# A change to a kernel

A Trainium2 kernel in Tile. Each change is traced through the code before it is run; then its result is given, and at the end why.

## The inputs

From the reference program:

~~~python
D_MODEL = 1024
BATCH = 1
SEQ = 256
DEPTH = 1
MEM_LEN = 256
NSA_HEADS = 8
NSA_GROUPS = 2
NSA_HPG = NSA_HEADS // NSA_GROUPS
NSA_DH = D_MODEL // 16
NSA_WIDTH = NSA_HEADS * NSA_DH
KV_WIDTH = NSA_GROUPS * NSA_DH
CMP_LEN = 32
CMP_STRIDE = 16
SEL_BLOCK = 64
SEL_TOP = 16
WINDOW = 512
NSA_QBLOCK = 64
CONV_WIDTH = D_MODEL // 2
CONV_K = 31
GLA_HEADS = 4
GLA_DK = D_MODEL // 16
GLA_DV = D_MODEL // 8
GLA_RANK = 16
GLA_TAU = 16.0
GLA_CHUNK = 64
REL_BUCKETS = 32
REL_MAX_DIST = 128
XA_HEADS = 4
XA_DH = D_MODEL // XA_HEADS
N_EXPERTS = 32
TOP_K = 4
D_EXPERT = D_MODEL
SWIGLU_ALPHA = 1.702
SWIGLU_LIMIT = 7.0
MOE_BLOCK = 128
N_BRANCH = 3
BRANCH_WIDTH = D_MODEL // 2
DEEPNORM_ALPHA = (2 * DEPTH) ** 0.25
DEEPNORM_BETA = (8 * DEPTH) ** -0.25
IN_SIZES = (NSA_WIDTH, 6 * KV_WIDTH, 3 * NSA_HEADS, 2 * CONV_WIDTH,
            GLA_HEADS * GLA_DK, GLA_HEADS * GLA_DK, GLA_HEADS * GLA_DV, GLA_RANK,
            GLA_HEADS * GLA_DV, N_BRANCH * D_MODEL)
~~~

The reference program's inputs, by name, type and shape:

~~~text
x: float32 [1, 256, 1024]
mem: float32 [1, 256, 1024]
rel_bias: float32 [32, 8]
w_in: float32 [1, 1024, 6952]
cmp_pe: float32 [1, 2, 32, 64]
cmp_w1: float32 [1, 2, 32, 64, 64]
cmp_b1: float32 [1, 2, 64]
cmp_w2: float32 [1, 2, 64, 64]
conv_w: float32 [1, 31, 512]
conv_b: float32 [1, 512]
conv_norm_g: float32 [1, 512]
conv_norm_b: float32 [1, 512]
gla_gate_w: float32 [1, 16, 256]
gla_gate_b: float32 [1, 256]
gla_norm_g: float32 [1, 128]
w_branch: float32 [1, 3, 512, 1024]
w_out: float32 [1, 1024, 1024]
xa_wq: float32 [1, 1024, 1024]
xa_wkv: float32 [1, 1024, 2048]
xa_wo: float32 [1, 1024, 1024]
router_w: float32 [1, 1024, 32]
router_b: float32 [1, 32]
expert_w_gu: float32 [1, 32, 1024, 2048]
expert_b_gu: float32 [1, 32, 2048]
expert_w_down: float32 [1, 32, 1024, 1024]
expert_b_down: float32 [1, 32, 1024]
norm_g: float32 [1, 3, 1024]
norm_b: float32 [1, 3, 1024]
~~~

## The kernel

This version passes the check below. Parts that the changes do not touch are left out, as marked.

~~~python
import math
from contextlib import ExitStack
import numpy as np
import concourse.bass as bass
import concourse.tile as tile
from concourse import mybir
import concourse._compat as _compat
def _warn_once_fixed(msg, *args, **kwargs):
    kwargs.pop("level", None)
_compat.warn_once_per_call_stack = _warn_once_fixed
_compat.log.warn_once_per_call_stack = _warn_once_fixed
try:
    bass.log.warn_once_per_call_stack = _warn_once_fixed
except Exception:
    pass
F32 = mybir.dt.float32
F32R = mybir.dt.float32r
I32 = mybir.dt.int32
U32 = mybir.dt.uint32
AF = mybir.ActivationFunctionType
ALU = mybir.AluOpType
AX = mybir.AxisListType
ENG = mybir.EngineType
PSUM = bass.MemoryType.PSUM
DRAM = bass.MemoryType.DRAM
P = 128
S = 256
D = 1024
E = 32
CAP = 64
ALPHA = 2.0 ** 0.25
NEG = -1.0e30
TAPS = 31
NCMP = 15
R0 = 6
RM = 12
class Front:
    def __init__(self, tc, I, dbg):
        self.tc, self.nc, self.I, self.dbg = tc, tc.nc, I, dbg
    def dump(self, name, ap):
        if self.dbg and name in self.dbg:
            self.nc.sync.dma_start(self.dbg[name], ap)
    def copy(self, out, in_, scale=1.0):
        self.nc.scalar.activation(out, in_, AF.Copy, scale=scale)
    def split(self, h, l, src):
        self.copy(h, src)
        self.nc.vector.tensor_sub(l, src, h.bitcast(F32))
    def transpose(self, out, in_):
        k = in_.shape[0]
        self.nc.tensor.transpose(out, in_, self.ident[0:k, 0:k])
    def bank(self):
        return self.ps_s.tile([P, 512], F32, name="s")
    def wslot(self, w, r0, c0, n, pair=False):
        t = self.ring.tile([P, 4, 512], F32, name="w")
        self.nc.sync.dma_start(t[:, :, :n], w[r0:r0 + 512, c0:c0 + n].rearrange("(j p) c -> p j c", p=P))
        h = self.wsp.tile([P, 4, 512], F32R, name="wh")
        l = self.wsp.tile([P, 4, 512], F32R, name="wl")
        if pair:
            for j in range(4):
                hv, lv = (a[:, j, :].rearrange("p (i g d) -> p i g d", i=4, g=2) for a in (h, l))
                self.split(hv, lv, t[:, j, :].rearrange("p (g i d) -> p i g d", g=2, i=4))
        else:
            self.split(h[:, :, :n], l[:, :, :n], t[:, :, :n])
        return h, l
    def project(self, w, c0, n, outs, x, nslots=2, pair=False):
        nc = self.nc
        xh, xl = x
        nb = 1 + max(o[0] for o in outs)
        banks = []
        for b in range(nb):
            bk = self.ps_b.tile([P, 512], F32, name="big")
            banks.append(bk)
        seen = set()
        for s in range(nslots):
            wh, wl = self.wslot(w, s * 512, c0, n, pair)
            for j in range(4):
                kt = s * 4 + j
                last = kt == nslots * 4 - 1
                for o in outs:
                    b, off = o[0], o[1]
                    if o[2] == 'T':
                        ops = ((o[3](wh, j), xh[:, kt, :]), (o[3](wh, j), xl[:, kt, :]), (o[3](wl, j), xh[:, kt, :]))
                        dst = banks[b][:, off:off + S]
                    else:
                        t = o[4]
                        ts = slice(t * P, t * P + P)
                        a, z = o[3]
                        ops = ((xh[:, kt, ts], wh[:, j, a:z]), (xh[:, kt, ts], wl[:, j, a:z]), (xl[:, kt, ts], wh[:, j, a:z]))
                        dst = banks[b][:, off:off + z - a]
                    for i, (l, r) in enumerate(ops):
                        nc.tensor.matmul(dst, l, r, start=(b not in seen), stop=(last and i == 2), skip_group_check=True)
                        seen.add(b)
        return banks
    @staticmethod
    def col(a):
        return lambda w, j: w[:, j, a:a + P]
    def projT(self, w, c0, x, nslots=2, pair=False):
        return self.project(w, c0, 512, [(m // 2, (m % 2) * S, 'T', self.col(m * P)) for m in range(4)], x, nslots, pair)
    def projN(self, w, c0, x, nslots=2):
        return self.project(w, c0, 512, [(t, 0, 'N', (0, 512), t) for t in range(2)], x, nslots)
    def to_T(self, pool, nat, nk, name, nbufs=None):
        h = pool.tile([P, nk, S], F32R, name=name + "h", bufs=nbufs)
        l = pool.tile([P, nk, S], F32R, name=name + "l", bufs=nbufs)
        for k2 in range(nk // 2):
            b = self.bank()
            for k in range(2):
                for t in range(2):
                    self.transpose(b[:, k * S + t * P:k * S + t * P + P],
                                   nat[:, t, (k2 * 2 + k) * P:(k2 * 2 + k) * P + P])
            v = b[:].rearrange("p (k t) -> p k t", k=2)
            self.split(h[:, 2 * k2:2 * k2 + 2, :], l[:, 2 * k2:2 * k2 + 2, :], v)
        return h, l
    def bcast_rows(self, dst, src):
        n = src.shape[-1]
        self.nc.scalar.dma_start(dst, bass.AP(tensor=src.tensor, offset=src.offset, ap=[[0, P], [1, n]]))
    def consts(self, cst):
        nc, I = self.nc, self.I
        self.ident = cst.tile([P, P], F32, name="ident")
        self.ones = cst.tile([P, P], F32, name="ones")
        nc.vector.memset(self.ones[:], 1.0)
        nc.gpsimd.affine_select(out=self.ident[:], in_=self.ones[:], pattern=[[-1, P]], compare_op=ALU.is_equal,
                                fill=0.0, base=0, channel_multiplier=1)
        self.nhalf = cst.tile([P, 8], F32, name="nhalf")
        nc.vector.memset(self.nhalf[:], -0.5)
    def rpow(self, pool, out, in_, eps, n):
        v = pool.tile([P, 8], F32, name="rp")
        self.nc.vector.tensor_scalar_add(v[:, :n], in_, eps)
        self.nc.gpsimd.tensor_tensor(out=out, in0=v[:, :n], in1=self.nhalf[:, :n], op=ALU.pow)
    def norm(self, pool, r, out, gb):
        nc = self.nc
        st = pool.tile([P, 2, 6], F32, name="st")
        for c in range(2):
            nc.vector.bn_stats(st[:, c, :], r[:, c * 512:c * 512 + 512])
        mv = pool.tile([P, 2], F32, name="mv")
        nc.vector.bn_aggr(mv[:], st[:])
        rs = pool.tile([P, 1], F32, name="rs")
        self.rpow(pool, rs[:], mv[:, 1:2], 1e-5, 1)
        nc.vector.tensor_scalar(out, r, mv[:, 0:1], rs[:, 0:1], op0=ALU.subtract, op1=ALU.mult)
        nc.vector.tensor_mul(out, out, gb[:, 0, :])
        nc.vector.tensor_add(out, out, gb[:, 1, :])
    def rel_table(self, pool):
        nc, I = self.nc, self.I
        rel = pool.tile([33, 8], F32, name="rel")
        nc.vector.memset(rel[:], NEG)
        nc.scalar.dma_start(rel[0:32, :], I['rel_bias'])
        oh = pool.tile([33, 512], F32, name="oh")
        nc.scalar.dma_start(oh[:], I['onehot'])
        q = pool.tile([P, 8, 512], F32, name="relq")
        for h in range(8):
            b = self.bank()
            nc.tensor.matmul(b[:], rel[:, h:h + 1].to_broadcast([33, P]), oh[:], start=True, stop=True)
            if h % 2:
                nc.vector.tensor_copy(q[:, h, :], b[:])
            else:
                self.copy(q[:, h, :], b[:])
        skew = self.dram.tile([P, 8, 512], F32, name="skew")
        nc.scalar.dma_start(skew[:], q[:])
        return skew
    def rel_wide(self, wide, skew):
        d = skew[:]
        self.nc.scalar.dma_start(wide[:], bass.AP(tensor=d.tensor, offset=d.offset + 127,
                                                  ap=[[8 * 512 - 1, P], [512, 8], [1, 384]]))
    def conv_in(self, pool):
        nc, I = self.nc, self.I
        w = I['w_in']
        rows = pool.tile([34, 512], F32, name="crow")
# ... lines 167 to 170 left out
        self.cp = cp = pool.tile([P, 4, 34], F32, name="cp")
# ... lines 172 to 175 left out
        u = pool.tile([P, 4, 30 + S], F32, name="cu")
        nc.vector.memset(u[:, :, 0:30], 0.0)
        sg = pool.tile([P, 4, S], F32, name="csg")
# ... lines 179 to 186 left out
    def conv_out(self, pool, opool):
        nc = self.nc
        u, cp = self.cu, self.cp
        y = pool.tile([P, 4, S], F32, name="cy")
# ... lines 191 to 195 left out
        omean = pool.tile([P, P], F32, name="omean")
# ... lines 197 to 201 left out
        sq = pool.tile([P, 4, S], F32, name="csg")
# ... lines 203 to 207 left out
        rs = pool.tile([P, 2], F32, name="crs")
# ... lines 209 to 215 left out
        sg = pool.tile([P, 4, S], F32, name="csg")
        nc.scalar.activation(sg[:], y[:], AF.Sigmoid)
        nc.vector.tensor_mul(y[:], y[:], sg[:])
        h = opool.tile([P, 4, S], F32R, name="boh")
        l = opool.tile([P, 4, S], F32R, name="bol")
        self.split(h[:], l[:], y[:])
        self.dump('conv', y[:])
        return h, l
    def gla_in(self, keep, pool):
        nc, I = self.nc, self.I
        w = I['w_in']
        self.gq = pool.tile([P, 2, S], F32, name="gq")
        self.gk = pool.tile([P, 2, S], F32, name="gk")
# ... lines 229 to 231 left out
        self.gv = pool.tile([P, 2, 512], F32, name="gv")
# ... lines 233 to 235 left out
        gg = pool.tile([P, P], F32, name="gg")
        self.bcast_rows(gg[:], I['gla_norm_g'])
        self.sgr = pool.tile([P, 2, 512], F32, name="sgr")
# ... lines 239 to 244 left out
    def misc_in(self, keep, pool):
        nc, I = self.nc, self.I
        w = I['w_in']
        mw = pool.tile([P, 8, 40], F32, name="mw")
        nc.scalar.dma_start(mw[:, :, 0:16], w[:, 3352:3368].rearrange("(j p) c -> p j c", p=P))
        nc.scalar.dma_start(mw[:, :, 16:40], w[:, 1280:1304].rearrange("(j p) c -> p j c", p=P))
        mh = pool.tile([P, 8, 40], F32R, name="mh")
        ml = pool.tile([P, 8, 40], F32R, name="ml")
# ... lines 253 to 262 left out
        ga = pool.tile([P, 2, 16], F32, name="ga")
        nc.vector.tensor_copy(ga[:], v[:, :, 0:16])
        self.ng = keep.tile([P, 2, 8, 3], F32, name="ng")
# ... lines 266 to 269 left out
        gaT = pool.tile([16, S], F32, name="gaT")
        nc.vector.tensor_copy(gaT[:], b[0:16, 0:S])
        gw = pool.tile([16, S], F32, name="gw")
# ... lines 273 to 276 left out
        z = pool.tile([P, 2, S], F32, name="gz")
        for m in range(2):
            nc.vector.tensor_scalar_add(z[:, m, :], b[:, m * S:m * S + S], self.rowc[:, m:m + 1])
        az = pool.tile([P, 2, S], F32, name="ge")
# ... lines 281 to 284 left out
        self.gB = pool.tile([P, 2, 2, P], F32, name="gB")
# ... lines 286 to 289 left out
    def gla(self, pool, opool):
        nc, I = self.nc, self.I
        lm = pool.tile([P, 6, P], I32, name="lm")
        nc.scalar.dma_start(lm[:], I['levels'])
        at = pool.tile([P, 2, 4, P], F32, name="gat")
        ax = pool.tile([P, 2, 2, P], F32, name="gax")
        nc.vector.memset(at[:], 0.0)
        B = self.gB[:].rearrange("p m t s -> p (m t s)")
        q = self.gq[:].rearrange("p m t -> p (m t)")
        k = self.gk[:].rearrange("p m t -> p (m t)")
        for lev in range(-1, 8):
            if lev < 0:
                L = R = None
            else:
# ... lines 304 to 306 left out
                dd = pool.tile([P, 512], F32, name="gd", bufs=2)
                xx = pool.tile([P, 512], F32, name="gx", bufs=3)
# ... lines 309 to 353 left out
        oc = pool.tile([P, 2, 512], F32, name="goc")
        for t in range(2):
# ... lines 356 to 362 left out
            ss = pool.tile([P, 4], F32, name="gss")
            junk = pool.tile([P, P], F32, name="junk")
# ... lines 365 to 367 left out
            rs = pool.tile([P, 4], F32, name="grs")
# ... lines 369 to 373 left out
        self.dump('gla', oc[:])
        return self.to_T(opool, oc, 4, "bo")
    def nsa_in(self, pool):
        nc, I = self.nc, self.I
        w = I['w_in']
        self.nq = pool.tile([P, 4, S], F32, name="nq")
# ... lines 380 to 382 left out
        pe = pool.tile([16, 2, P], F32, name="pe")
        for kv in range(2):
            nc.scalar.dma_start(pe[:, kv, :], I['cmp_pe'][kv].rearrange("(a b) d -> a (b d)", b=2))
        b = self.bank()
        for kv in range(2):
            self.transpose(b[:, kv * 16:kv * 16 + 16], pe[:, kv, :])
        peT = pool.tile([P, 2, 16], F32, name="peT")
        nc.vector.tensor_copy(peT[:], b[:, 0:32].rearrange("p (a l) -> p a l", a=2))
        b = self.project(w, 512, 512, [(0, 0, 'T', self.col(0)), (0, S, 'T', self.col(P)), (1, 0, 'T', self.col(2 * P)),
                                       (1, S, 'N', (384, 512), 0), (1, S + P, 'N', (384, 512), 1)], self.x)
        self.nk = pool.tile([P, 2, S], F32, name="nk")
        self.nv = pool.tile([P, 2, 2, P], F32, name="nv")
        blk = pool.tile([P, 2, 16, 2, NCMP], F32, name="blk")
        for kv in range(2):
            for g in range(2):
                for lp in range(2):
                    src = b[0][g * 64:g * 64 + 64, kv * S + lp:kv * S + lp + 1]
                    src = bass.AP(tensor=src.tensor, offset=src.offset, ap=[src.ap[0], [2, 16], [16, NCMP]])
                    rr = slice(lp * 64, lp * 64 + 64)
                    nc.vector.tensor_add(blk[rr, kv, :, g, :], src, peT[rr, kv, :, None].to_broadcast([64, 16, NCMP]))
        self.copy(self.nk[:, 0, :], b[1][:, 0:S])
        self.copy(self.nv[:, 0], b[1][:, S:].rearrange("p (t c) -> p t c", t=2))
# ... lines 405 to 407 left out
        w1 = self.ring.tile([P, 2, 16, 64], F32, name="w")
        for kv in range(2):
            nc.sync.dma_start(w1[:, kv], I['cmp_w1'][kv].rearrange("(a b) d e -> (b d) a e", b=2))
        w2 = pool.tile([P, 64], F32, name="cw2")
        nc.scalar.dma_start(w2[:], I['cmp_w2'].rearrange("k d e -> (k d) e"))
        b = self.bank()
        for kv in range(2):
            for a in range(16):
                nc.tensor.matmul(b[kv * 64:kv * 64 + 64, 0:30], w1[:, kv, a, :], blk[:, kv, a].rearrange("p g c -> p (g c)"),
                                 start=(a == 0), stop=(a == 15), skip_group_check=True)
        y = pool.tile([P, 30], F32, name="cmy")
        nc.vector.tensor_scalar_add(y[:], b[:, 0:30], self.rowc[:, 2:3])
        t2 = pool.tile([P, 30], F32, name="cmt")
# ... lines 421 to 433 left out
        self.kc = pool.tile([P, NCMP], F32, name="kc")
        nc.vector.tensor_copy(self.kc[:], b[:, 0:NCMP])
        self.vc = pool.tile([NCMP, P], F32, name="vc")
        nc.vector.tensor_copy(self.vc[:], b2[0:NCMP, 0:P])
    def nsa(self, pool, opool, wide):
        nc = self.nc
        oa = pool.tile([P, 2, 512], F32, name="noa")
        for t in range(2):
            ts = slice(t * P, t * P + P)
            for br in range(3):
                acc = self.bank()
                sums = pool.tile([P, 8], F32, name="nsum")
                for g in range(2):
# ... lines 447 to 451 left out
                    s = pool.tile([P, 4, 16] if br == 0 else [P, 4, S], F32, name="nsc" if br == 0 else "ns", bufs=3)
# ... lines 453 to 462 left out
                    mx = pool.tile([P, 4], F32, name="nmx")
# ... lines 464 to 470 left out
                    for j in range(1 if br == 0 else t + 1):
# ... lines 472 to 475 left out
                        pt = pool.tile([P, 4, P], F32, name="npt", bufs=3)
# ... lines 477 to 486 left out
                cf = pool.tile([P, 8], F32, name="ncf")
# ... lines 488 to 496 left out
                else:
                    tmp = pool.tile([P, 8, 64], F32, name="ntmp")
                    nc.vector.tensor_mul(tmp[:], av, cb)
                    nc.vector.tensor_add(ov, ov, tmp[:])
        self.dump('nsa', oa[:])
        return self.to_T(opool, oa, 4, "bo")
    def merge(self, pool, merged, br, o, first, last, mh, ml):
        nc, I = self.nc, self.I
        for half in range(2):
            g = pool.tile([P, 4, S], F32, name="mg")
# ... lines 507 to 510 left out
            for i in range(2):
# ... lines 512 to 516 left out
                else:
                    nc.vector.tensor_mul(gi, gi, v)
                    nc.vector.tensor_add(merged[:, ms, :], merged[:, ms, :], gi)
                if last:
                    self.split(mh[:, ms, :], ml[:, ms, :], merged[:, ms, :])
    def out_norm(self, pool, w, o, res, out, gb):
# ... lines 523 to 525 left out
        for c in range(4):
            bk = self.ps_b.tile([P, 512], F32, name="big")
# ... lines 528 to 543 left out
    def mem_kv(self, pool, kT, v):
        nc, I = self.nc, self.I
        mem = self.ring.tile([P, 2, D], F32, name="w")
# ... lines 547 to 556 left out
    def xattn(self, pool, x1, kT, v):
        nc, I = self.nc, self.I
        x1T = self.to_T(pool, x1, 8, "xo")
        q = pool.tile([P, 8, S], F32, name="xq")
# ... lines 561 to 564 left out
        pt = pool.tile([P, 4, 2, S], F32, name="xpt")
        for t in range(2):
            ts = slice(t * P, t * P + P)
            p = pool.tile([P, 4, S], F32, name="xp", bufs=2)
            mx = pool.tile([P, 4], F32, name="xmx", bufs=2)
            sm = pool.tile([P, 4], F32, name="xsm", bufs=2)
# ... lines 571 to 584 left out
            for h in range(4):
                nc.vector.tensor_scalar_mul(p[:, h, :], p[:, h, :], sm[:, h:h + 1])
            for mt in range(2):
                b = self.bank()
                for h in range(4):
                    self.transpose(b[:, h * P:h * P + P], p[:, h, mt * P:mt * P + P])
                src = b[:].rearrange("p (h q) -> p h q", h=4)
                if mt:
                    self.copy(pt[:, :, mt, ts], src)
                else:
                    nc.vector.tensor_copy(pt[:, :, mt, ts], src)
        oh = pool.tile([P, 8, S], F32R, name="xoh")
        ol = pool.tile([P, 8, S], F32R, name="xol")
        for h in range(4):
            b = self.bank()
            for dt in range(2):
                for mt in range(2):
                    nc.tensor.matmul(b[:, dt * S:dt * S + S], v[:, mt, h * S + dt * P:h * S + dt * P + P], pt[:, h, mt, :],
                                     start=(mt == 0), stop=(mt == 1))
            self.split(oh[:, 2 * h:2 * h + 2, :], ol[:, 2 * h:2 * h + 2, :], b[:].rearrange("p (k t) -> p k t", k=2))
        return oh, ol
class Moe:
    def __init__(self, f, ring_of):
        self.f, self.nc, self.tc, self.I = f, f.nc, f.tc, f.I
        self.ring_of = ring_of
    def route(self, cst, wk, x2):
        nc, I, f = self.nc, self.I, self.f
        rw = wk.tile([P, 8, E], F32, name="rw", bufs=1)
        nc.scalar.dma_start(rw[:], I['router_w'].rearrange("(j p) e -> p j e", p=P))
        rb = wk.tile([P, E], F32, name="rb", bufs=1)
        f.bcast_rows(rb[:], I['router_b'])
        ioe = cst.tile([P, E], F32, name="ioe")
        nc.gpsimd.iota(ioe[:], pattern=[[1, E]], base=0, channel_multiplier=0, allow_small_or_imprecise_dtypes=True)
        tri = wk.tile([P, P], F32, name="tri", bufs=1)
        nc.gpsimd.affine_select(out=tri[:], in_=f.ones[:], pattern=[[1, P]], compare_op=ALU.is_gt, fill=0.0, base=0,
                                channel_multiplier=-1)
        xT = wk.tile([P, 8, S], F32, name="x2T", bufs=1)
        for k2 in range(4):
            b = f.bank()
            for k in range(2):
                for t in range(2):
                    f.transpose(b[:, k * S + t * P:k * S + t * P + P], x2[:, t, (k2 * 2 + k) * P:(k2 * 2 + k) * P + P])
            src = b[:].rearrange("p (k t) -> p k t", k=2)
            if k2 % 2:
                nc.vector.tensor_copy(xT[:, 2 * k2:2 * k2 + 2, :], src)
            else:
                f.copy(xT[:, 2 * k2:2 * k2 + 2, :], src)
        self.G = G = cst.tile([P, 2, E], F32, name="G")
        M = wk.tile([P, 2, E], F32, name="M", bufs=1)
        for t in range(2):
            b = f.bank()
            for kt in range(8):
                nc.tensor.matmul(b[:, 0:E], xT[:, kt, t * P:t * P + P], rw[:, kt, :], start=(kt == 0), stop=(kt == 7))
            lg = wk.tile([P, E], F32, name="lg")
            nc.vector.tensor_add(lg[:], b[:, 0:E], rb[:])
            m8 = wk.tile([P, 8], F32, name="m8")
            nc.vector.max(m8[:], lg[:])
            i8 = wk.tile([P, 8], U32, name="i8")
            nc.vector.max_index(i8[:], m8[:], lg[:])
            fi = wk.tile([P, 4], F32, name="fi")
            nc.vector.tensor_copy(fi[:], i8[:, 0:4])
            nm = wk.tile([P, 1], F32, name="nm")
            nc.vector.tensor_scalar_mul(nm[:], m8[:, 0:1], -1.0)
            ex = wk.tile([P, 4], F32, name="ex")
            sm = wk.tile([P, 1], F32, name="sm")
            nc.scalar.activation(ex[:], m8[:, 0:4], AF.Exp, bias=nm[:, 0:1], accum_out=sm[:])
            nc.vector.reciprocal(sm[:], sm[:])
            nc.vector.tensor_scalar_mul(ex[:], ex[:], sm[:, 0:1])
            for k in range(4):
                if k == 0:
                    nc.vector.tensor_scalar(G[:, t, :], ioe[:], fi[:, 0:1], ex[:, 0:1], op0=ALU.is_equal, op1=ALU.mult)
                    nc.vector.tensor_scalar(M[:, t, :], ioe[:], fi[:, 0:1], None, op0=ALU.is_equal)
                else:
                    tg = wk.tile([P, E], F32, name="tg")
                    nc.vector.tensor_scalar(tg[:], ioe[:], fi[:, k:k + 1], ex[:, k:k + 1], op0=ALU.is_equal, op1=ALU.mult)
                    nc.vector.tensor_add(G[:, t, :], G[:, t, :], tg[:])
                    nc.vector.scalar_tensor_tensor(M[:, t, :], ioe[:], fi[:, k:k + 1], M[:, t, :], op0=ALU.is_equal, op1=ALU.add)
        self.posm = posm = cst.tile([P, 2, E], F32, name="posm")
        b = f.bank()
        nc.tensor.matmul(b[:, 0:E], tri[:], M[:, 0, :], start=True, stop=True)
        nc.tensor.matmul(b[:, E:2 * E], tri[:], M[:, 1, :], start=True, stop=False)
        nc.tensor.matmul(b[:, E:2 * E], f.ones[:], M[:, 0, :], start=False, stop=True)
        nc.tensor.matmul(b[0:1, 2 * E:3 * E], f.ones[:, 0:1], M[:, 0, :], start=True, stop=False)
        nc.tensor.matmul(b[0:1, 2 * E:3 * E], f.ones[:, 0:1], M[:, 1, :], start=False, stop=True)
        nc.vector.tensor_scalar_add(posm[:], b[:, 0:2 * E].rearrange("p (t e) -> p t e", t=2), 1.0)
        nc.vector.tensor_mul(posm[:], posm[:], M[:])
        nc.vector.tensor_scalar_add(posm[:], posm[:], -1.0)
        self.cnt = cst.tile([1, E], I32, name="cnt")
        nc.vector.tensor_copy(self.cnt[:], b[0:1, 2 * E:3 * E])
    def load(self, e):
        W = []
        for k in range(8):
            w = self.ring_of()
            self.nc.sync.dma_start(w[:].rearrange("p a b -> p (a b)"), self.I['expert_w_gu'][e, k * P:k * P + P, :])
            W.append(w[:].rearrange("p a b -> p (a b)"))
        for k in range(4):
            w = self.ring_of()
            self.nc.sync.dma_start(w[:].rearrange("p a b -> p (a b)").rearrange("p (j d) -> p j d", j=2),
                                   self.I['expert_w_down'][e, k * 2 * P:(k + 1) * 2 * P, :].rearrange("(j p) d -> p j d", p=P))
            W.append(w[:].rearrange("p a b -> p (a b)"))
        return W
    def setup(self, cst, wk, pm, y, x2h, x2l):
        nc, I, f = self.nc, self.I, self.f
        self.y, self.wk, self.pm, self.x2h, self.x2l = y, wk, pm, x2h, x2l
        self.io = cst.tile([P, CAP], F32, name="io")
        nc.gpsimd.iota(self.io[:], pattern=[[1, CAP]], base=0, channel_multiplier=0, allow_small_or_imprecise_dtypes=True)
        self.bg = cst.tile([P, 2 * D], F32, name="bg")
        nc.gpsimd.memset(self.bg[:], 0.0)
        nc.scalar.dma_start(self.bg[0:E, :], I['expert_b_gu'])
        bd = wk.tile([P, D], F32, name="bd", bufs=1)
        nc.gpsimd.memset(bd[:], 0.0)
        nc.scalar.dma_start(bd[0:E, :], I['expert_b_down'])
        GT = wk.tile([P, 2, P], F32, name="GT", bufs=1)
        nc.gpsimd.memset(GT[:], 0.0)
        b = pm.tile([P, 512], F32, name="m")
        for t in range(2):
            f.transpose(b[0:E, t * P:t * P + P], self.G[:, t, :])
        nc.vector.tensor_copy(GT[0:E], b[0:E, 0:S].rearrange("p (t q) -> p t q", t=2))
        for t in range(2):
            for c in range(2):
                nc.tensor.matmul(y[:, t, c, :], GT[:, t, :], bd[:, c * 512:c * 512 + 512], start=True, stop=False,
                                 skip_group_check=True)
    def block(self, e, blk, W, last):
        nc, f, wk, pm, y = self.nc, self.f, self.wk, self.pm, self.y
        pe = wk.tile([P, 2, CAP], F32R, name="pe")
        for t in range(2):
            nc.vector.tensor_scalar(pe[:, t, :], self.io[:], float(CAP * blk), self.posm[:, t, e:e + 1], op0=ALU.add,
                                    op1=ALU.is_equal)
        pf = pe[:].bitcast(F32)
        pg = wk.tile([P, 2, 2, CAP], F32, name="pg")
        for t in range(2):
            nc.vector.tensor_scalar_mul(pg[:, t], pf[:, t, None, :].to_broadcast([P, 2, CAP]), self.G[:, t, e:e + 1])
        b = pm.tile([P, 512], F32, name="m")
        for t in range(2):
            f.transpose(b[:, t * P:t * P + P], pg[:, t].rearrange("p a s -> p (a s)"))
        pgT = wk.tile([P, 2, P], F32, name="pgT")
        f.copy(pgT[:], b[:, 0:S].rearrange("p (t q) -> p t q", t=2))
        b = pm.tile([P, 512], F32, name="m")
        for d in range(8):
            ds_ = slice(d * P, d * P + P)
            for i, (x, t) in enumerate(((self.x2h, 0), (self.x2l, 0), (self.x2h, 1), (self.x2l, 1))):
                nc.tensor.matmul(b[:, d * CAP:d * CAP + CAP], x[:, t, ds_], pe[:, t, :], start=(i == 0), stop=(i == 3))
        xT = wk.tile([P, 8, CAP], F32, name="xT")
        nc.vector.tensor_copy(xT[:], b[:].rearrange("p (d s) -> p d s", d=8))
        gu = self.pgu.tile([P, 2, 512], F32, name="gu")
        for k in range(9):
            for c in range(4):
                h, j = c % 2, c // 2
                cs = slice(c * 512, c * 512 + 512)
                if k == 0:
                    l, r = f.ident[:, e:e + 1].to_broadcast([P, CAP]), self.bg[:, cs]
                else:
                    l, r = xT[:, k - 1, :], W[k - 1][:, cs]
                nc.tensor.matmul(gu[64 * h:64 * h + 64, j, :], l, r, start=(k == 0), stop=(k == 8), skip_group_check=True)
        gc = wk.tile([P, 512], F32, name="gc")
        nc.vector.tensor_scalar_min(gc[:], gu[:, 0, :], 7.0)
        sg = wk.tile([P, 512], F32, name="sg")
        nc.scalar.activation(sg[:], gc[:], AF.Sigmoid, scale=1.702)
        uc = wk.tile([P, 512], F32, name="uc")
        nc.vector.tensor_scalar(uc[:], gu[:, 1, :], 7.0, -7.0, op0=ALU.min, op1=ALU.max)
        nc.vector.tensor_mul(gc[:], gc[:], sg[:])
        nc.vector.scalar_tensor_tensor(uc[:], uc[:], 1.0, gc[:], op0=ALU.add, op1=ALU.mult)
        b = pm.tile([P, 512], F32, name="m")
        for j in range(4):
            f.transpose(b[:, j * P:j * P + P], uc[:, j * P:j * P + P])
        hT = wk.tile([P, 4, 2, CAP], F32, name="hT")
        nc.vector.tensor_copy(hT[:], b[:].rearrange("p (j h s) -> p j h s", j=4, h=2))
        pd = self.pgu.tile([P, 512], F32, name="pd")
        for k in range(8):
            h, j = k // 4, k % 4
            for c in range(2):
                nc.tensor.matmul(pd[64 * c:64 * c + 64, :], hT[:, j, h, :],
                                 W[8 + k // 2][:, (k % 2) * D + c * 512:(k % 2) * D + c * 512 + 512],
                                 start=(k == 0), stop=(k == 7), skip_group_check=True)
        ye = wk.tile([P, 512], F32, name="ye")
        f.copy(ye[:], pd[:])
        for t in range(2):
            for c in range(2):
                nc.tensor.matmul(y[:, t, c, :], pgT[64 * c:64 * c + 64, t, :], ye[64 * c:64 * c + 64, :], start=False,
                                 stop=last, skip_group_check=True)
    def run(self, ne=E):
        nc, tc = self.nc, self.tc
        for e in range(ne):
            W = self.load(e)
            self.block(e, 0, W, e == ne - 1)
            n = nc.values_load(self.cnt[0:1, e:e + 1], engines=[ENG.PE, ENG.Activation, ENG.DVE], min_val=0, max_val=S)
            with tc.If(n > CAP):
                self.block(e, 1, W, e == ne - 1)
                with tc.If(n > 2 * CAP):
                    self.block(e, 2, W, e == ne - 1)
                    self.block(e, 3, W, e == ne - 1)
def hybrid_layer(tc, I, out, dbg=None, stop=None, ne=E):
    nc = tc.nc
    f = Front(tc, I, dbg)
    left, right = "left", "right"
    with ExitStack() as top:
        cst = top.enter_context(tc.tile_pool(name="cst", bufs=1))
        f.ring = top.enter_context(tc.tile_pool(name="ring", bufs=R0, side="right"))
        f.dram = top.enter_context(tc.tile_pool(name="dram", bufs=1, space=DRAM))
        f.consts(cst)
        front = ExitStack()
        f.ps_b = front.enter_context(tc.tile_pool(name="ps_b", bufs=4, space=PSUM))
        f.ps_s = front.enter_context(tc.tile_pool(name="ps_s", bufs=4, space=PSUM))
        f.wsp = front.enter_context(tc.tile_pool(name="wsp", bufs=2))
        mix = ExitStack()
        keep = mix.enter_context(tc.tile_pool(name="keep", bufs=1))
        xn = f.ring.tile([P, 2, D], F32, name="w")
        xv = I['x'].rearrange("(t p) d -> p t d", p=P)
        for t in range(2):
            nc.sync.dma_start(xn[:, t, :], xv[:, t, :])
        f.x = f.to_T(keep, xn, 8, "x")
        rows3 = keep.tile([3, P], F32, name="rows3")
        nc.scalar.dma_start(rows3[0:2, :], I['gla_gate_b'].rearrange("a (m p) -> (a m) p", p=P))
        nc.scalar.dma_start(rows3[2:3, :], I['cmp_b1'].rearrange("k d -> (k d)")[None, :])
        f.rowc = keep.tile([P, 3], F32, name="rowc")
        b = f.bank()
        f.transpose(b[:, 0:3], rows3[:])
        nc.vector.tensor_copy(f.rowc[:], b[:, 0:3])
        with tc.tile_pool(name="relp", bufs=1) as relp:
            skew = f.rel_table(relp)
        outs = mix.enter_context(tc.tile_pool(name="outs", bufs=2))
        conv = ExitStack()
        glap = conv.enter_context(tc.tile_pool(name="glap", bufs=1))
        convp = conv.enter_context(tc.tile_pool(name="convp", bufs=1))
        f.conv_in(convp)
        f.misc_in(keep, glap)
        f.gla_in(keep, glap)
        ob = f.conv_out(convp, outs)
        oc = f.gla(glap, outs)
        conv.close()
        nsap = ExitStack()
        np_ = nsap.enter_context(tc.tile_pool(name="nsap", bufs=1, reuse_waits="tile"))
        wide = np_.tile([P, 8, 384], F32, name="wide")
        f.rel_wide(wide, skew)
        f.nsa_in(np_)
        mgp = nsap.enter_context(tc.tile_pool(name="mgp", bufs=2, reuse_waits="tile"))
        merged = keep.tile([P, 8, S], F32, name="merged")
        f.merge(mgp, merged, 1, ob, True, False, None, None)
        oa = f.nsa(np_, outs, wide)
        f.merge(mgp, merged, 2, oc, False, False, None, None)
        mh = keep.tile([P, 8, S], F32R, name="xh")
        ml = keep.tile([P, 8, S], F32R, name="xl")
        f.merge(mgp, merged, 0, oa, False, True, mh, ml)
        nsap.close()
        x2pool = top.enter_context(tc.tile_pool(name="x2p", bufs=1, side="right", reuse_waits="tile"))
        x2h = x2pool.tile([P, 2, D], F32R, name="x2h")
        x2l = x2pool.tile([P, 2, D], F32R, name="x2l")
        x1p = ExitStack()
        x1 = x1p.enter_context(tc.tile_pool(name="x1p", bufs=1, side="right", reuse_waits="tile")).tile([P, 2, D], F32, name="x1")
        with tc.tile_pool(name="resp", bufs=1, reuse_waits="tile") as rp:
            gb = rp.tile([P, 2, D], F32, name="gb")
            f.bcast_rows(gb[:, 0, :], I['norm_g'][0:1, :])
            f.bcast_rows(gb[:, 1, :], I['norm_b'][0:1, :])
            res = rp.tile([P, 2, D], F32, name="res")
            nc.scalar.dma_start(res[:], xv)
            f.out_norm(rp, I['w_out'], (mh, ml), res, x1, gb)
        f.dump('x1', x1[:])
        mix.close()
        xa = ExitStack()
        xap = xa.enter_context(tc.tile_pool(name="xap", bufs=1, reuse_waits="tile"))
        kT = xap.tile([P, 8, S], F32, name="kT")
        v = xap.tile([P, 2, D], F32, name="v")
        f.mem_kv(xap, kT, v)
        o = f.xattn(xap, x1, kT, v)
        gb = xap.tile([P, 2, D], F32, name="xgb")
        f.bcast_rows(gb[:, 0, :], I['norm_g'][1:2, :])
        f.bcast_rows(gb[:, 1, :], I['norm_b'][1:2, :])
        x2 = xap.tile([P, 2, D], F32, name="x2")
        f.out_norm(xap, I['xa_wo'], o, x1, x2, gb)
        f.dump('x2', x2[:])
        for t in range(2):
            f.split(x2h[:, t, :], x2l[:, t, :], x2[:, t, :])
        seq = [0]
        moe = Moe(f, None)
        with tc.tile_pool(name="rtp", bufs=2, reuse_waits="tile") as rtp:
            moe.route(cst, rtp, x2)
        xa.close()
        x1p.close()
        front.close()
        mo = ExitStack()
        mcst = mo.enter_context(tc.tile_pool(name="mcst", bufs=1, reuse_waits="tile"))
        wk = mo.enter_context(tc.tile_pool(name="wk", bufs=2, reuse_waits="tile"))
        moe.pgu = mo.enter_context(tc.tile_pool(name="pgu", bufs=1, space=PSUM))
        pm = mo.enter_context(tc.tile_pool(name="pm", bufs=1, space=PSUM))
        yp = mo.enter_context(tc.tile_pool(name="yp", bufs=1, space=PSUM))
        y = yp.tile([P, 2, 2, 512], F32, name="y")
        with tc.tile_pool(name="stp", bufs=1, reuse_waits="tile") as stp:
            moe.setup(mcst, stp, pm, y, x2h, x2l)
        moe.wk = wk
        rm = ExitStack()
        rmp = rm.enter_context(tc.tile_pool(name="rmp", bufs=RM, reuse_waits="tile"))
        def ring_of():
            i = seq[0] % (R0 + RM)
            seq[0] += 1
            if i < R0:
                w = f.ring.tile([P, 4, 512], F32, name="w")
            else:
                w = rmp.tile([P, 4, 512], F32, name="w2")
            return w
        moe.ring_of = ring_of
        moe.run(ne)
        rm.close()
        with tc.tile_pool(name="fin", bufs=2, reuse_waits="tile") as fp:
            gb = fp.tile([P, 2, D], F32, name="fgb", bufs=1)
            f.bcast_rows(gb[:, 0, :], I['norm_g'][2:3, :])
            f.bcast_rows(gb[:, 1, :], I['norm_b'][2:3, :])
            for t in range(2):
                r = fp.tile([P, D], F32, name="fr")
                o = fp.tile([P, D], F32, name="fo")
                for c in range(2):
                    cs = slice(c * 512, c * 512 + 512)
                    nc.vector.scalar_tensor_tensor(r[:, cs], x2h[:, t, cs].bitcast(F32), ALPHA, y[:, t, c, :],
                                                   op0=ALU.mult, op1=ALU.add)
                    nc.vector.scalar_tensor_tensor(r[:, cs], x2l[:, t, cs].bitcast(F32), ALPHA, r[:, cs],
                                                   op0=ALU.mult, op1=ALU.add)
                f.norm(fp, r[:], o[:], gb)
                nc.sync.dma_start(out[t * P:t * P + P, :], o[:])
        mo.close()
_INS = ['x', 'mem', 'rel_bias', 'w_in', 'cmp_pe', 'cmp_w1', 'cmp_b1', 'cmp_w2', 'conv_w', 'conv_b', 'conv_norm_g',
        'conv_norm_b', 'gla_gate_w', 'gla_gate_b', 'gla_norm_g', 'w_branch', 'w_out', 'xa_wq', 'xa_wkv', 'xa_wo',
        'router_w', 'router_b', 'expert_w_gu', 'expert_b_gu', 'expert_w_down', 'expert_b_down', 'norm_g', 'norm_b']
_ROWS = {'conv_b', 'conv_norm_g', 'conv_norm_b', 'gla_gate_b', 'gla_norm_g', 'router_b'}
def _constants():
    m = np.arange(512)
    dist = 255 - m
    n = np.maximum(dist, 0)
    ratio = np.log(np.maximum(n, 1).astype(np.float32) / np.float32(16)) / np.float32(math.log(8))
    large = 16 + (ratio * np.float32(16)).astype(np.int32)
    bucket = np.where(n < 16, n, np.minimum(large, 31))
    bucket = np.where(dist < 0, 32, bucket)
    onehot = (np.arange(33)[:, None] == bucket[None, :]).astype(np.float32)
    s, t = np.arange(P)[:, None], np.arange(P)[None, :]
    levels = [s == t]
    for lev in range(5):
        w = 1 << lev
        levels.append((s // (2 * w) == t // (2 * w)) & (s % (2 * w) < w) & (t % (2 * w) >= w))
    levels = np.ascontiguousarray(np.stack(levels, 1).astype(np.int32))
    return {'onehot': onehot, 'levels': levels}
def _arrays(inputs):
    arrays = {}
    for name in _INS:
        a = np.ascontiguousarray(inputs[name])
        if name != 'rel_bias':
            a = a[0]
        if name in _ROWS:
            a = a[None, :]
        arrays[name] = np.ascontiguousarray(a)
    arrays.update(_constants())
    return arrays
def kernel(**inputs):
    import concourse.bacc as _bacc
    import concourse.tile as _tile
    from concourse.bass_utils import run_bass_kernel_spmd as _run
    nc = _bacc.Bacc("TRN2", target_bir_lowering=False, num_devices=1)
    arrays, aps = {}, {}
    for name, a in _arrays(inputs).items():
        arrays[f"in_{name}_dram"] = a
        aps[name] = nc.dram_tensor(f"in_{name}_dram", a.shape, mybir.dt.from_np(a.dtype), kind="ExternalInput").ap()
    out = nc.dram_tensor("out_0_dram", (1, S, D), F32, kind="ExternalOutput").ap()
    with _tile.TileContext(nc) as tc:
        hybrid_layer(tc, aps, out[0])
    r = _run(nc, [arrays], core_ids=[0])
    return r.results[0]["out_0_dram"]
~~~

## The check

Each version is built for the chip and then run in the instruction-level simulator with its race detector on. The run must end, and the outputs must be finite and agree with the reference within bounds. A version can fail by a data race, a semaphore race, a deadlock, NaN or inf, wrong values, a read of memory that it has not written, or a refusal by the build. The simulator fills memory that was never written with NaN and refuses most reads of bytes that still belong to an earlier tile. Tile gives a tile its slot at its first write; tiles of one tag take their slots in the order in which the code first writes them, while other ready work may be reordered; a deadlock over slots is found when the kernel is built.

## Change 1, to the kernel above

~~~diff
--- before.py
+++ after.py
@@ -704,8 +704,8 @@
             for c in range(2):
                 nc.tensor.matmul(y[:, t, c, :], GT[:, t, :], bd[:, c * 512:c * 512 + 512], start=True, stop=False,
                                  skip_group_check=True)
-    def block(self, e, blk, W, last):
-        nc, f, wk, pm, y = self.nc, self.f, self.wk, self.pm, self.y
+    def maps(self, e, blk):
+        nc, wk = self.nc, self.wk
         pe = wk.tile([P, 2, CAP], F32R, name="pe")
         for t in range(2):
             nc.vector.tensor_scalar(pe[:, t, :], self.io[:], float(CAP * blk), self.posm[:, t, e:e + 1], op0=ALU.add,
@@ -714,18 +714,26 @@
         pg = wk.tile([P, 2, 2, CAP], F32, name="pg")
         for t in range(2):
             nc.vector.tensor_scalar_mul(pg[:, t], pf[:, t, None, :].to_broadcast([P, 2, CAP]), self.G[:, t, e:e + 1])
+        return pe, pg
+    def gather(self, pe, pg):
+        nc, f, wk, pm = self.nc, self.f, self.wk, self.pm
         b = pm.tile([P, 512], F32, name="m")
         for t in range(2):
             f.transpose(b[:, t * P:t * P + P], pg[:, t].rearrange("p a s -> p (a s)"))
-        pgT = wk.tile([P, 2, P], F32, name="pgT")
+        pgT = wk.tile([P, 2, P], F32, name="pgT", bufs=3)
         f.copy(pgT[:], b[:, 0:S].rearrange("p (t q) -> p t q", t=2))
         b = pm.tile([P, 512], F32, name="m")
         for d in range(8):
             ds_ = slice(d * P, d * P + P)
             for i, (x, t) in enumerate(((self.x2h, 0), (self.x2l, 0), (self.x2h, 1), (self.x2l, 1))):
                 nc.tensor.matmul(b[:, d * CAP:d * CAP + CAP], x[:, t, ds_], pe[:, t, :], start=(i == 0), stop=(i == 3))
-        xT = wk.tile([P, 8, CAP], F32, name="xT")
-        nc.vector.tensor_copy(xT[:], b[:].rearrange("p (d s) -> p d s", d=8))
+        return pgT, b
+    def xT_of(self, b):
+        xT = self.wk.tile([P, 8, CAP], F32, name="xT", bufs=3)
+        self.nc.vector.tensor_copy(xT[:], b[:].rearrange("p (d s) -> p d s", d=8))
+        return xT
+    def up(self, e, W, xT):
+        nc, f = self.nc, self.f
         gu = self.pgu.tile([P, 2, 512], F32, name="gu")
         for k in range(9):
             for c in range(4):
@@ -736,6 +744,9 @@
                 else:
                     l, r = xT[:, k - 1, :], W[k - 1][:, cs]
                 nc.tensor.matmul(gu[64 * h:64 * h + 64, j, :], l, r, start=(k == 0), stop=(k == 8), skip_group_check=True)
+        return gu
+    def act(self, gu):
+        nc, f, wk, pm = self.nc, self.f, self.wk, self.pm
         gc = wk.tile([P, 512], F32, name="gc")
         nc.vector.tensor_scalar_min(gc[:], gu[:, 0, :], 7.0)
         sg = wk.tile([P, 512], F32, name="sg")
@@ -749,7 +760,10 @@
             f.transpose(b[:, j * P:j * P + P], uc[:, j * P:j * P + P])
         hT = wk.tile([P, 4, 2, CAP], F32, name="hT")
         nc.vector.tensor_copy(hT[:], b[:].rearrange("p (j h s) -> p j h s", j=4, h=2))
-        pd = self.pgu.tile([P, 512], F32, name="pd")
+        return hT
+    def down(self, e, W, hT, pgT, last):
+        nc, f, wk, pm, y = self.nc, self.f, self.wk, self.pm, self.y
+        pd = pm.tile([P, 512], F32, name="m")
         for k in range(8):
             h, j = k // 4, k % 4
             for c in range(2):
@@ -762,17 +776,33 @@
             for c in range(2):
                 nc.tensor.matmul(y[:, t, c, :], pgT[64 * c:64 * c + 64, t, :], ye[64 * c:64 * c + 64, :], start=False,
                                  stop=last, skip_group_check=True)
+    def block(self, e, blk, W, last):
+        pgT, b = self.gather(*self.maps(e, blk))
+        self.down(e, W, self.act(self.up(e, W, self.xT_of(b))), pgT, last)
     def run(self, ne=E):
         nc, tc = self.nc, self.tc
+        pgT, b = self.gather(*self.maps(0, 0))
+        xT = self.xT_of(b)
         for e in range(ne):
             W = self.load(e)
-            self.block(e, 0, W, e == ne - 1)
+            last = e == ne - 1
+            if not last:
+                m = self.maps(e + 1, 0)
+            gu = self.up(e, W, xT)
+            if not last:
+                pgT1, b = self.gather(*m)
+            hT = self.act(gu)
+            if not last:
+                xT = self.xT_of(b)
+            self.down(e, W, hT, pgT, last)
+            if not last:
+                pgT = pgT1
             n = nc.values_load(self.cnt[0:1, e:e + 1], engines=[ENG.PE, ENG.Activation, ENG.DVE], min_val=0, max_val=S)
             with tc.If(n > CAP):
-                self.block(e, 1, W, e == ne - 1)
+                self.block(e, 1, W, last)
                 with tc.If(n > 2 * CAP):
-                    self.block(e, 2, W, e == ne - 1)
-                    self.block(e, 3, W, e == ne - 1)
+                    self.block(e, 2, W, last)
+                    self.block(e, 3, W, last)
 def hybrid_layer(tc, I, out, dbg=None, stop=None, ne=E):
     nc = tc.nc
     f = Front(tc, I, dbg)
@@ -865,7 +895,7 @@
         mcst = mo.enter_context(tc.tile_pool(name="mcst", bufs=1, reuse_waits="tile"))
         wk = mo.enter_context(tc.tile_pool(name="wk", bufs=2, reuse_waits="tile"))
         moe.pgu = mo.enter_context(tc.tile_pool(name="pgu", bufs=1, space=PSUM))
-        pm = mo.enter_context(tc.tile_pool(name="pm", bufs=1, space=PSUM))
+        pm = mo.enter_context(tc.tile_pool(name="pm", bufs=2, space=PSUM))
         yp = mo.enter_context(tc.tile_pool(name="yp", bufs=1, space=PSUM))
         y = yp.tile([P, 2, 2, 512], F32, name="y")
         with tc.tile_pool(name="stp", bufs=1, reuse_waits="tile") as stp:
@@ -882,7 +912,8 @@
                 w = rmp.tile([P, 4, 512], F32, name="w2")
             return w
         moe.ring_of = ring_of
-        moe.run(ne)
+        with tc.manual_schedule():
+            moe.run(ne)
         rm.close()
         with tc.tile_pool(name="fin", bufs=2, reuse_waits="tile") as fp:
             gb = fp.tile([P, 2, D], F32, name="fgb", bufs=1)
~~~

### Trace

1. The diff, in order.
   - `block` is cut up; its first part becomes `maps(e, blk)`, which writes `pe` and `pg` (tags of `wk`).
   - `gather(pe, pg)` takes two "m" banks; `pgT` gets `bufs=3`; the second bank is returned unread.
   - `xT_of(b)` writes `xT`, now `bufs=3`.
   - `up` fills `gu` (two banks of `pgu`) and returns it.
   - `act` ends in `hT`, through one "m" bank.
   - `down` puts `pd` in `pm` under "m" instead of `pgu`, writes `ye` and adds to `y`.
   - `block` calls the pieces in sequence.
   - `run` prefetches expert e+1's map and gather around expert e.
   - `pm` goes to `bufs=2`.
   - `moe.run` runs inside `tc.manual_schedule()`.

2. PSUM banks. Before: `gu` 2, `pd` 1, `pm` 1, `y` [2,2,512] fp32 = 4, in all 8. After: `gu` 2, `pm` 2, `y` 4, again 8. `pd` is [128,512] fp32, one 2 KiB bank, the same shape as the other "m" tiles. The front's eight banks are freed by `front.close()` first. The count is exact and fits.

3. SBUF in the expert phase, in bytes per partition. `cst`: 512+512+32+128+256+256+128 = 1824. `ring`: 6×8192 = 49152. `x2h`, `x2l`: 16384. `mcst`: `io` 256 + `bg` 8192 = 8448. `wk` one copy: `pe` 512, `pg` 1024, `pgT` 1024, `xT` 2048, `gc`/`sg`/`uc` 6144, `hT` 2048, `ye` 2048 = 14848; twice is 29696. `rmp`: 12×8192 = 98304. Old total 203808. The third `pgT` and `xT` add 1024+2048, giving 206880. The Trainium skill's SBUF page gives about 208 KiB usable, so about 6,000 bytes remain. `stp` is closed before `rmp` opens, and `fin` opens after `rm.close()`.

4. "m" slots, prologue and e=0. `gather` writes A0 (transposes), ACT copies it to `pgT`, then B0 holds the gather; `xT_of(b)` reads B0. In trip 0: `maps(1)` needs no bank; `up(0)` uses `gu`. `gather` writes A1, copies it out, then writes B1. Could `act` starve, because B1 is still unread when C needs a bank? A1's only reader, `f.copy(pgT[:], ...)`, stands before B1, so C takes A1's slot. `xT = self.xT_of(b)` then reads B1, and D (`pd`) comes only afterwards in the code. C is read into `hT` before `down`. Never more than two are live, and every release precedes its claimant in the code.

5. A middle trip, e=15, has the same sequence for expert 16. In an `If`, `block(15,1)` needs A, B, C, D one after another: A copied, B read at once by `xT_of`, C read by `hT`, D by `ye`. At entry the only unfinished "m" tile is D of the straight path, whose reader `f.copy(ye[:], pd[:])` stands before the `If`. No cycle. At e=31 `last` is true: no `maps`, no `gather`, no `xT_of`; `pgT` and `xT` are those made in trip 30.

6. `pe` and `pg` with two slots: trip 0 holds the pair of expert 1 from `maps(1)` until `gather(*m)`, both before the `If`. `block(0,1)`, `(0,2)`, `(0,3)` each use theirs at once. Nothing is held across the branch.

7. `pgT` and `xT` are held across the branch. In trip e: `pgT(e)` is read by `down(e)` and `pgT(e+1)` is already written, two live. Entering the `If`, `pgT(e)` is finished, `pgT(e+1)` is live, and up to three more are written. Could the third, block 3, demand the slot of `pgT(e+1)`, whose reader stands after the `If`? Under strict rotation over three slots it would, and that would be a cycle. The allocator described hands out slots from the free pool: block 1's tile is free after its own `down`, so block 3 has a slot besides the live one. The same count holds for `xT`: `xT(e+1)` plus one inside a block. The closing rests on free-pool allocation, so a little risk stays with how releases behave around a branch.

8. Do values carried across the branch get written on every path? `pgT1`, `b` and `xT` for e+1 are all written before `values_load`, outside `tc.If`; `up(e+1)` reads `xT` and `down(e+1)` reads `pgT1`. The taken branch assigns only locals inside `block`, so Python's `pgT` and `xT` stay those of e+1.

9. Weights. `load(e)` takes 12 ring tiles of 18. e=0 takes six `w` and six `w2`; e=1 takes six `w2`, then six `w`, waiting for readers of `W(0)`, including those in the `If`, all earlier in the code. The branch names PE, Activation and DVE, and the pieces inside it use only tensor, scalar and vector instructions, so SP's loads are outside it. `gather` and `maps` read no `W`.

10. Accumulation. Gather groups: each d slice starts at i=0 and ends at i=3 before the next start; the bits cleared belong to finished columns. `pd`: c=0 writes partitions 0-63, c=1 64-127; both start at k=0, in different quadrants, so neither clears the other. A stale bank from `act` or `gather` is harmless, since each first write starts. `gu` is complete before `act`, and the interleaved gather writes another bank. `y`: started in `setup`; all later matmuls use `start=False`, and no start touches its banks.

11. Bank collisions. While PE gathers into "m", DVE reads `gu`: other banks. `xT_of` reads B while PE may write D; C is in the other slot, and B's slot is reused only after the read, with a tracked dependency. The `y` matmuls with K=64 at partition 0 and 64 go to c=0 and c=1, different banks; after them come `gu` or "m" writes, so no two row tiles share a bank.

12. Names and state. `maps`, `gather` and `xT_of` use `self.wk`, set by `moe.wk = wk` before `run`, so not the closed `stp`. `self.pm`, `self.x2h`, `self.y`, `self.io` come from `setup`. `up` defines `f` for `f.ident`; `act` and `down` define `wk` and `pm`. `ye`'s two slots turn over by program order. Operand engines and dtypes are unchanged; ACT and DVE read PSUM as before.

13. Does `tc.manual_schedule()` remove waits? It is entered around traced Tile code with no hand-written semaphore; the order kept is that of the code, and steps 4 to 9 show that order to be free of cycles. Its combination with branches stays an open point of this trace.

14. Weighing. No fault is certain or shown to be possible. The riskiest new access is the read of `xT` and `pgT` of e+1 after a branch with up to three blocks; it is closed by `bufs=3` and by each block finishing with its own tile before the next. The forecast is a pass, with the remaining doubt on slots held across the nested `If` and on the scheduling call.

Verdict before the run: it passes the check (chance of passing: 80 in 100).

### Result

The version deadlocked.

~~~text
DeadlockException: Deadlock detected!
Tile pgT_4482 (needed by I-4472, BassTileConditionalBlock from kernel.py::801) is waiting for a slot of tag 'pgT' (without tag= or offset=, a tile's tag is its name) of pool 'wk' (bufs=3); only 1 of that tag's slots is held (by pgT_4385), but this control-flow block can't start until as many are free as its body uses.
Tile w_4849 (needed by I-4850, InstDMACopy from kernel.py::678) is waiting for a slot of tag 'w' (without tag= or offset=, a tile's tag is its name) of pool 'ring' (bufs=6); all of that tag's slots are held by w_4315, w_4317, w_4319, w_4321, w_4323, w_4325.
If the tiles on a line above must be live at the same time, raise bufs= for their tag or give some of them another tag.
  line 975, in kernel: with _tile.TileContext(nc) as tc:
~~~

## Trying a fix

The first line says that the conditional block cannot start: tag 'pgT' of pool 'wk' has bufs=3, pgT_4385 holds one slot, and the block wants as many free as its body uses. The body of `with tc.If(n > CAP):` writes three `pgT` tiles, in blocks 1, 2 and 3, so it wants three and finds two. The held tile is the prefetched `pgT1`, read only by `down` of the next expert, after the branch. Step 7 counted one slot for the blocks in turn, but the branch reserves its slots on entry. The second line follows: w_4849 waits for weights that the blocked branch still reads. One repair is to supply 1+3 slots. `xT` is likewise carried across and written three times inside, so it has the same fault. A fourth slot for each keeps the prefetch.

~~~diff
--- before.py
+++ after.py
@@ -721,5 +721,5 @@
         for t in range(2):
             f.transpose(b[:, t * P:t * P + P], pg[:, t].rearrange("p a s -> p (a s)"))
-        pgT = wk.tile([P, 2, P], F32, name="pgT", bufs=3)
+        pgT = wk.tile([P, 2, P], F32, name="pgT", bufs=4)
         f.copy(pgT[:], b[:, 0:S].rearrange("p (t q) -> p t q", t=2))
         b = pm.tile([P, 512], F32, name="m")
@@ -730,5 +730,5 @@
         return pgT, b
     def xT_of(self, b):
-        xT = self.wk.tile([P, 8, CAP], F32, name="xT", bufs=3)
+        xT = self.wk.tile([P, 8, CAP], F32, name="xT", bufs=4)
         self.nc.vector.tensor_copy(xT[:], b[:].rearrange("p (d s) -> p d s", d=8))
         return xT
~~~

One carried tile plus three in the body fills four slots, for `pgT` and `xT` alike. The extra slots cost 1024+2048 bytes, so the expert phase rises from 206880 to 209952 of about 212,800 bytes. `pe`, `pg`, "m", `gu`, `hT` and `ye` have their last readers before the branch, so none is held over it. The remaining risk is a second fault in the scheduling call or the space total; a pass is likely. Chance of passing: 86 in 100.

The patched version passed the check.

The run confirms that four `pgT` slots and four `xT` slots together clear the build deadlock and pass; it does not test the `xT` edit alone, and the patched version was not run on a chip. The patch cures the fault: it meets the branch's demand and keeps the prefetch and the code order. It gives up 3072 bytes per partition. Tags of their own for the tiles that `block` writes would be another place to mend.

## Why change 1 failed

The rule comes from the message: as it puts it, this control-flow block can't start until as many of the tag's slots are free as its body uses, likely capped at the tag's slot count. The starting kernel wrote a tag such as `xT` three times in the branch with two slots, but held none across it; its demand was likely capped at the tag's slot count. The prefetch took that protection away.

On a chip. The build stops while the instructions are being ordered, so no program exists and nothing reaches a chip.

The trace in hindsight. Step 7 went wrong, at the right place. It named the held tile and the three tiles of the body, then closed the case with "block 1's tile is free after its own `down`, so block 3 has a slot besides the live one". That assumed slots are claimed one by one inside the branch, and it was never tested against a branch that starts as a unit. The numbers stood in the printed code; the rule stands in the message.

Step 9 is right that the readers of `W(0)` come earlier in the code; the ring loads stop only because the branch among those readers cannot start. Step 13's statement that "steps 4 to 9 show that order to be free of cycles" fails with step 7: the order kept there puts the blocked branch before the reader of the held tile. Step 14's claim that no fault was shown to be possible, and that the read after the branch is "closed by `bufs=3`", falls with step 7. The sums of steps 2 and 3 recount correctly, and the space that step 3 found was enough for the patched version.

To carry over. When a prefetch keeps a tile live across a Tile `If`, add the tiles of that tag held at its entry to all that its body writes, nested branches included, and compare the sum with `bufs`. Reuse of a slot between blocks inside the branch did not lower that demand here.
